# A change to a kernel

A Trainium2 kernel in Tile. Each change is traced through the code before it is run; then its result is given, and at the end why.

## The inputs

From the reference program:

~~~python
D_MODEL = 1024
BATCH = 1
SEQ = 512
DEPTH = 1
GRID_W = 64
CTX_LEN = 256
RET_HEADS = 4
RET_DK = 128
RET_DV = 128
RET_CHUNK = 128
GLA_HEADS = 4
GLA_DK = 64
GLA_DV = 128
GLA_RANK = 16
GLA_TAU = 16.0
GLA_CHUNK = 64
RET_WIDTH = RET_HEADS * RET_DV
GLA_WIDTH = GLA_HEADS * GLA_DV
D_MIX = RET_WIDTH + GLA_WIDTH
D_FF = 2816
N_MOD = 9
ROPE_BASE = 10000.0
EPS = 1e-6
IN_WIDTHS = (RET_HEADS * RET_DK, RET_HEADS * RET_DK, RET_WIDTH, RET_WIDTH,
             GLA_HEADS * GLA_DK, GLA_HEADS * GLA_DK, GLA_WIDTH, GLA_WIDTH, GLA_RANK, GLA_RANK)
IN_COLS = sum(IN_WIDTHS)
IN_SPLITS = tuple(int(v) for v in np.cumsum(IN_WIDTHS)[:-1])
N_ATTN_HEADS = 8
HEAD_DIM = 64
ATTN_WIDTH = N_ATTN_HEADS * HEAD_DIM
N_RG_BLOCKS = 8
RG_WIDTH = 512
RG_BLOCK = RG_WIDTH // N_RG_BLOCKS
MIX_WIDTH = ATTN_WIDTH + RG_WIDTH
IN_COLS_2 = 3 * ATTN_WIDTH + 2 * RG_WIDTH
DILATED_PATTERNS = ((128, 1), (512, 4), (2048, 16))
BAND_BLOCK = 64
ROPE_THETA = 10000.0
CONV_WIDTH = 4
RG_C = 8.0
def setup_inputs(seed=0):
    out = dict(first_inputs(seed))
    for name, value in second_inputs(seed + 1).items():
        if name != "x":
            out[name + "_2"] = value
    return out
def setup_inputs(seed=0):
    import zlib
    import numpy as np
    out = dict(_drawn_inputs(seed))
    spreads = {}
    factors = {'norm1_w': 5.843,
     'ret_norm_w': 6.61,
     'gla_norm_w': 6.976,
     'norm3_w': 6.271,
     'rg_a_b_2': 8.0,
     'rg_x_b_2': 8.0,
     'norm_cross_g_2': 8.0,
     'norm_mem_g_2': 6.988,
     'norm_mlp_g_2': 5.491}
    for name, (base, spread) in spreads.items():
        noise = np.random.default_rng([zlib.crc32(name.encode()), seed]).standard_normal(out[name].shape)
        drawn = base * np.exp(spread * noise) if base else spread * noise
        out[name] = jnp.asarray(drawn.astype(out[name].dtype))
    for name, factor in factors.items():
        out[name] = (out[name] * factor).astype(out[name].dtype)
    return out
~~~

## The kernel

This version passes the check below. Parts that the changes do not touch are left out, as marked.

~~~python
import math
from contextlib import ExitStack
import numpy as np
import concourse.bass as bass
import concourse.tile as tile
from concourse import mybir
from concourse.masks import make_identity
from concourse._compat import with_exitstack
F32 = mybir.dt.float32
F32R = mybir.dt.float32r
I32 = mybir.dt.int32
U8 = mybir.dt.uint8
AF = mybir.ActivationFunctionType
ALU = mybir.AluOpType
P = 128
D = 1024
NK = D // P
NL = 512
NC = 256
DFF = 2816
NF = DFF // P
DFF2 = 4096
EPS = 1e-6
FFN1_GROUPS = (6, 6, 5, 5)
FFN2_GROUPS = (8, 7, 7)
# ... lines 26 to 31 stand in the diff
FIRST = 7
MOST = {"as": 2, "at": 2, "gl": 2, "gs": 2, "gx": 2, "rs": 2, "cs": 2, "ctp": 2, "rgr": 2, "rgi": 2}
LEVELS = (1, 2, 4, 8, 16, 32)
VEC = {}
_n = 0
for _name, _w in (
    ("norm1_w", 8), ("norm2_w", 8), ("norm3_w", 8), ("final_norm_w", 8),
# ... lines 39 to 46 left out
class View:
# ... lines 48 to 53 left out
    def __getitem__(self, key):
        return self._with(lambda ap: ap[key], self._probe()[key])
# ... lines 56 to 65 left out
    def bitcast(self, dtype):
        return self._with(lambda ap: ap.bitcast(dtype), self._probe())
# ... lines 68 to 72 left out
class Planned(View):
    STRETCH = 256
    def __init__(self, make, key, dtype, shape):
        n = max(1, shape[1] // self.STRETCH) if len(shape) == 2 and key[0] != "pp" else 1
        super().__init__(self, (), tuple(shape), tuple(range(n)))
        self.make, self.key, self.dtype, self.got = make, key, dtype, None
        self.keys = (key,)
        self.writer, self.readers = [None] * n, [[] for _ in range(n)]
        self.first = self.last = None
        self.left = 0
    def __getitem__(self, key):
        v = super().__getitem__(key)
        if len(self.parts) > 1 and isinstance(key, tuple) and len(key) == 2 and isinstance(key[1], slice):
            at = range(self.shape[1])[key[1]]
# ... lines 87 to 93 left out
class Engine:
    def __init__(self, plan, name, engine):
        self._plan, self._name, self._engine = plan, name, engine
    def __getattr__(self, method):
        def call(*args, **kwargs):
            self._plan.add(self._name, self._engine, method, args, kwargs)
        return call
TABLES = {
    AF.Exp: (0, 6), AF.Tanh: (0, 2, 8, 10, 11, 18), AF.Sigmoid: (2,), AF.Silu: (18,), AF.Sin: (9, 18),
    AF.Sqrt: (3,), AF.Ln: (5, 6), AF.Gelu_apprx_tanh: (11,),
}
class Plan:
    HOP = 130
    HOPS = {("PE", "ACT"): 190, ("PE", "DVE"): 190, ("DVE", "PE"): 250, ("ACT", "PE"): 250}
    CHAIN = 130
# ... lines 109 to 116 stand in the diff
        self.caps[(pool.name, tag)] = bufs - spare
        t = Planned(lambda: pool.tile(shape, dtype, tag=tag, name=name, bufs=bufs), (pool.name, tag), dtype, shape)
        if most:
            t.keys += (("kind", kind),)
            self.caps[t.keys[1]] = most
        return t
    def add(self, name, engine, method, args, kwargs):
        outs = [args[0]] + ([kwargs["accum_out"]] if "accum_out" in kwargs else [])
        outs = [x for x in outs if isinstance(x, View)]
        ins = [x for x in list(args[1:]) + [v for k, v in kwargs.items() if k != "accum_out"] if isinstance(x, View)]
        i = len(self.ops)
        deps = set()
        for x in ins:
            deps.update(x.tile.writer[p] for p in x.parts)
        for x in outs:
            for p in x.parts:
                deps.add(x.tile.writer[p])
                deps.update(x.tile.readers[p])
        for x in ins:
            for p in x.parts:
                x.tile.readers[p].append(i)
# ... lines 138 to 140 left out
        deps.discard(None)
        deps.discard(i)
        tiles = {x.tile for x in ins + outs}
        for t in tiles:
            t.left += 1
            t.last = i
            if t.first is None:
                t.first = i
        func = None
# ... lines 150 to 156 stand in the diff
        if name == "PE":
            n = cols(args[0])
            rhs = args[2] if method == "matmul" else args[1]
            if method == "matmul" and rhs.tile.dtype == F32R and n >= 256:
                self.warm = True
                return 0.422 * n
            part = 1 if args[0].shape[0] != 64 else 0.75 if n == 64 else 0.53
# ... lines 164 to 170 stand in the diff
        if name == "ACT":
            return 93 + 0.833 * n + 93 * sum(isinstance(kwargs.get(k), View) for k in ("bias", "scale", "accum_out"))
        if name == "POOL":
            return 150 + 2.1 * n
        if method == "reciprocal":
            return 60 + 6.3 * n
        if method == "tensor_tensor_reduce":
            return 330 + 1.04 * n
        pointers = sum(isinstance(x, View) and x.shape == (128, 1) for x in args[1:])
        fast = method in ("tensor_copy", "tensor_scalar", "memset") and not any(x.tile.key[0] == "pp" for x in ins)
        return 66 + (0.53 if fast else 1.04) * n + 60 * pointers
    def issue(self):
        ops, n = self.ops, len(self.ops)
        waiting = [len(o[5]) for o in ops]
        after = [[] for _ in ops]
        for i, o in enumerate(ops):
            for d in o[5]:
                after[d].append(i)
        ready = [0.0] * n
        load = {}
        for key, cap in self.caps.items():
            load[key] = np.zeros(n + 1, np.int32)
        seen = set()
        for o in ops:
            for t in o[6]:
                if t not in seen:
                    seen.add(t)
                    for key in t.keys:
                        load[key][t.first : t.last + 1] += 1
        for key, v in load.items():
            assert v.max() <= self.caps[key], f"{key}: {v.max()} tiles at once for {self.caps[key]} places"
        free = {key: [0.0] * cap for key, cap in self.caps.items()}
        engines = sorted({o[0] for o in ops})
        avail = {e: [] for e in engines}
        for i in range(n):
            if waiting[i] == 0:
                avail[ops[i][0]].append(i)
# ... lines 208 to 214 left out
        def allowed(i):
            when = 0.0
            need = {}
            for t in ops[i][6]:
                if t not in ahead:
                    for key in t.keys:
                        k, first = need.get(key, (0, 0))
                        need[key] = k + 1, max(first, t.first)
            for key, (k, first) in need.items():
                if len(free[key]) < k:
                    return None
                if first > oldest and load[key][oldest:first].max() + k > self.caps[key]:
                    return None
                when = max(when, sorted(free[key])[k - 1])
            return when
        def pick(e):
            t0, choice = None, None
            cand = []
            for i in avail[e]:
                if i > oldest + self.WINDOW:
                    continue
                w = allowed(i)
                if w is not None:
                    cand.append((max(ready[i], w, clock[e]), i))
            if not cand:
                return None
            first = min(c[0] for c in cand)
# ... lines 242 to 247 stand in the diff
            if e == "ACT":
                stay = [c for c in now if ops[c[1]][8] is None or table in ops[c[1]][8]]
                old = min(now, key=lambda c: c[1])
                if stay and not (first - ready[old[1]] > self.PATIENCE):
                    now = stay
            c = min(now, key=lambda c: c[1])
            return c
        while oldest < n:
            for e in list(stale):
                best[e] = pick(e)
# ... lines 258 to 270 stand in the diff
            start[i] = t0
            stale.add(e)
            for t in tiles:
                begins = t not in ahead
                if begins:
                    for key in t.keys:
                        free[key].remove(min(free[key]))
                        if t.first > oldest:
                            load[key][oldest : t.first] += 1
                    ahead[t] = oldest
                left[t] -= 1
                if left[t] == 0:
                    for key in t.keys:
                        free[key].append(landed + self.HOP)
                        load[key][max(oldest, ahead[t]) : t.last + 1] -= 1
                    stale.update(engines)
                elif begins:
                    stale.update(engines)
            for j in after[i]:
                waiting[j] -= 1
                same = ops[j][0] == e
                hop = (0 if e in ("SP", "PE") else self.CHAIN) if same else self.HOPS.get((e, ops[j][0]), self.HOP)
                ready[j] = max(ready[j], landed + hop)
                if waiting[j] == 0:
                    avail[ops[j][0]].append(j)
                    stale.add(ops[j][0])
# ... lines 297 to 302 left out
        for i in order:
            name, engine, method, args, kwargs, _, tiles = ops[i][:7]
            begun = {t.key for t in tiles if t.got is None}
            args = [x.real() if isinstance(x, View) else x for x in args]
            kwargs = {k: x.real() if isinstance(x, View) else x for k, x in kwargs.items()}
            ins = getattr(engine, method)(*args, **kwargs).ins
            behind = {previous[key].name for key in (name, *begun) if key in previous}
# ... lines 310 to 316 left out
def tile_two_blocks(ctx: ExitStack, tc: tile.TileContext, a: dict, out: bass.AP, dbg=None):
    nc = tc.nc
    dbg = dbg or {}
    plan = Plan(tc)
    V, S_, G, T = (plan.engine(x, y) for x, y in (("DVE", nc.vector), ("ACT", nc.scalar), ("POOL", nc.gpsimd), ("PE", nc.tensor)))
    sync = plan.engine("SP", nc.sync)
    cp = ctx.enter_context(tc.tile_pool(name="cp", bufs=1))
    wp = ctx.enter_context(tc.tile_pool(name="wp", bufs=2))
    sp = ctx.enter_context(tc.tile_pool(name="sp", bufs=SLOTS))
    tp = ctx.enter_context(tc.tile_pool(name="tp", bufs=2))
    pp = ctx.enter_context(tc.tile_pool(name="pp", bufs=8, space=bass.MemoryType.PSUM))
    counter = [0]
    def fresh(base):
        counter[0] += 1
        return f"{base}_{counter[0]}"
    def slot(base="s"):
        return plan.tile(sp, [P, 512], F32, "s", fresh(base), SLOTS)
    def slotr(base="r"):
        return plan.tile(sp, [P, 512], F32R, "s", fresh(base), SLOTS)
# ... lines 336 to 339 left out
    def bank(base="p"):
        return plan.tile(pp, [P, 512], F32, "ps", fresh(base), 8, 0, base, MOST.get(base, 0))
    def wide4(base="w4"):
        return plan.tile(tp, [P, 1024], F32, "w4", fresh(base), 4)
    def small(cols, base="c", dt=F32):
        return plan.tile(cp, [P, cols], dt, fresh("t_" + base), fresh(base), 1)
# ... lines 346 to 348 left out
    ident = small(P, "ident")
    make_identity(nc, ident.handle())
    wide = small(P, "wide")
    V.memset(wide, 1.0)
    ones = wide[:, :1]
    vec = small(NVEC, "vec")
    sync.dma_start(vec, a["vecs"])
# ... lines 356 to 365 stand in the diff
        lo = plan.tile(wp, [P, 1024], F32R, "wl", fresh("wl"), WBUFS)
        split(hi[:, :cols], lo[:, :cols], raw[:, :cols], by)
        return hi, lo
    def split(dst_hi, dst_lo, src, by=V):
        S_.activation(dst_hi, src, AF.Copy)
        by.tensor_tensor(dst_lo, src, dst_hi.bitcast(F32), op=ALU.subtract)
    def product(dst, x, y, start=True, stop=True):
        T.matmul(dst, x[0], y[0], start=start, stop=False)
        T.matmul(dst, x[0], y[1], start=False, stop=False)
        T.matmul(dst, x[1], y[0], start=False, stop=stop)
    def gemm(outs, lhs, rhs):
        n = len(lhs)
        for k in range(n):
            for s, o in enumerate(outs):
                T.matmul(o, lhs[k][0], rhs[s][k][0], start=(k == 0), stop=False)
                T.matmul(o, lhs[k][0], rhs[s][k][1], start=False, stop=False)
        for k in range(n):
            for s, o in enumerate(outs):
                T.matmul(o, lhs[k][1], rhs[s][k][0], start=False, stop=(k == n - 1))
# ... lines 385 to 388 left out
    def wspare(ap, width=P):
        raw, parts = wraw(ap, 1024), []
        for i in range(2):
            two = slotr("sh"), slotr("sl")
            split(*two, raw[:, 512 * i : 512 * i + 512])
            parts += wcols(two, 512 // width, width)
        return parts
    def sumsq(parts, add=True, base="ss", by=V):
        n = parts[0][0].shape[-1]
        terms = []
        for i, (x, sc) in enumerate(parts):
            q = slot(base)[:, :n]
            S_.activation(q, x, AF.Square, scale=sc)
            if add and terms and i + 1 < len(parts):
                by.tensor_tensor(terms[0], terms[0], q, op=ALU.add)
            else:
                terms.append(q)
        return terms
    def colsum(terms, dst):
        n = terms[0].shape[-1] // P
        for t in range(n):
            for i, q in enumerate(terms):
                T.matmul(dst[:, t : t + 1], q[:, t * P : (t + 1) * P], ones, start=(i == 0), stop=(i == len(terms) - 1))
# ... lines 412 to 427 stand in the diff
            T.matmul(dst[:, t * P : (t + 1) * P], y[:, t : t + 1].to_broadcast([P, P]), ident, start=True, stop=True)
    def rstd(views, by=V):
        n = views[0].shape[-1]
# ... lines 431 to 436 stand in the diff
        spread(rstd(views, by), n // P, rb)
        return rb[:, :n]
    def factors(y, *scales):
        rb = bank("rb")
        spread(y, 4, rb)
        made = [slot("fac") for _ in scales]
        for t, sc in zip(made, scales):
            S_.activation(t, rb, AF.Copy, scale=sc)
        return made
    class Stream:
        def __init__(self, n, x):
            self.n, self.x, self.h = n, x, None
        def room(self):
            if self.n == 512:
                self.h = [(slotr("hh"), slotr("hl")) for _ in range(NK)]
            else:
                two = [slotr("h2") for _ in range(NK)]
                self.h = [(t[:, :NC], t[:, NC:]) for t in two]
# ... lines 455 to 458 left out
    def fill(st, a, b, rb, gain, shift):
        for k in range(NK):
            h = slot("h")[:, : b - a]
            V.scalar_tensor_tensor(h, st.x[k][:, a:b], gain(k), rb, op0=ALU.mult, op1=ALU.mult)
# ... lines 463 to 465 left out
    def renorm(gain, shift):
        def f(span):
# ... lines 468 to 470 left out
            fill(st, a, b, rms_rstd([x[:, a:b] for x in st.x]), gain(st), shift(st))
        return f
    def carry(gain):
        def f(o):
            if o == 0:
                lat.room()
            hi, lo = lat.h[o]
            S_.activation(hi, lat.x[o], AF.Copy, scale=gain(o))
            V.scalar_tensor_tensor(lo, lat.x[o], gain(o), hi.bitcast(F32), op0=ALU.mult, op1=ALU.subtract)
# ... lines 480 to 482 left out
    def gemm_span(lhs, span, pairs):
        st, a, b = span
        po = bank()[:, : b - a]
        gemm([po], lhs, [cutp(pairs, a, b)])
        return po
    def project(lhs, pairs_of, update, streams, after=None, each=None):
        whole = [(st, 0, st.n) for st in streams]
        for o in range(NK if after is None else NK - TAIL):
            ps = [bank()[:, : st.n] for st in streams]
# ... lines 492 to 503 left out
    def spans_of(streams):
        lat = streams[0]
        return [(lat, 0, 256), (lat, 256, 512), *((st, 0, st.n) for st in streams[1:])]
    def load(n, name, ap):
        per = 512 // n
        t = [slot(name) for _ in range(NK // per)]
        for k, x in enumerate(t):
            sync.dma_start(x, ap[:, per * k : per * k + per])
        return Stream(n, [t[k // per][:, (k % per) * n : (k % per + 1) * n] for k in range(NK)])
    mod = [[[small(1, "mod") for _ in range(NK)] for _ in range(2)] for c in range(2)]
    mod += [[small(NK, "mod") for _ in range(2 if c < 5 else 1)] for c in range(2, 9)]
# ... lines 515 to 527 stand in the diff
        t = small(8, "gain")
        V.tensor_scalar(t, mod[c][s], 1.0, None, op0=ALU.add)
        V.tensor_mul(t, t, col(name, 0, 8))
        return lambda k: t[:, k : k + 1]
    def shift_of(c, s):
        return lambda k: mod[c][s][:, k : k + 1]
    def half_gate(c, s):
        t = small(8, "gate")
        V.tensor_scalar(t, mod[c][s], 0.5, None, op0=ALU.mult)
        return lambda k: t[:, k : k + 1]
    dp = ctx.enter_context(tc.tile_pool(name="dp", bufs=1, space=bass.MemoryType.DRAM))
    md = plan.tile(dp, [P, 4, NL], F32, "md", "md", 1)
    def memory():
        mem.room()
        for k in range(NK):
            hi, lo = mem.h[k]
            gain = col("norm_mem_g_2", k)
            S_.activation(hi, mem.x[k], AF.Copy, scale=gain)
            V.scalar_tensor_tensor(lo, mem.x[k], gain, hi.bitcast(F32), op0=ALU.mult, op1=ALU.subtract)
        ck2 = [slot("ck") for _ in range(2)]
        for u in range(4):
# ... lines 549 to 555 stand in the diff
            V.tensor_mul(ck2[u // 2][:, (u % 2) * NC : (u % 2 + 1) * NC], po, memf[:, :NC])
            yield
        cv = [slot("cv") for _ in range(2)]
        for u in range(2):
            w = wspare(a["w_cv"][u][:, :1024], 256) + wspare(a["w_cv"][u][:, 1024:], 256)
            for m in range(2):
                po = bank()[:, :256]
                tok_major(w, mem.h, m, po)
                S_.activation(cv[m][:, u * 256 : (u + 1) * 256], po, AF.Copy, scale=y[:, m : m + 1])
# ... lines 565 to 573 stand in the diff
        for k in range(NK):
            gain, b = small(1, "gain"), mod[0][s][k]
            ada_first(1, s, k, junk)
            V.scalar_tensor_tensor(gain, mod[1][s][k], 1.0, col("norm1_w", k), op0=ALU.add, op1=ALU.mult)
            ada_first(0, s, k, junk)
            x = slot("xn")[:, : st.n]
            V.tensor_mul(x, st.x[k], rb)
            hi, lo = st.h[k]
            S_.activation(hi, x, AF.Identity, scale=gain, bias=b)
            S_.activation(x, x, AF.Identity, scale=gain, bias=b)
            V.tensor_sub(lo, x, hi.bitcast(F32))
            yield
    def conditions(s):
        t = wide4("cond")
# ... lines 588 to 601 stand in the diff
            T.matmul(sums[i], ups[i][k][0], lat.h[k][0], start=(k == 0), stop=False)
            T.matmul(sums[i], ups[i][k][0], lat.h[k][1], start=False, stop=False)
            T.matmul(sums[i], ups[i][k][1], lat.h[k][0], start=False, stop=(k == NK - 1))
    for k in range(NK):
        next(normal)
        for i in range(len(ups)):
            begin(i, k)
        for i in range(len(ups), min(FIRST, k + 2)):
# ... lines 610 to 619 stand in the diff
            if st not in made:
                made[st] = f(0 if st is lat else 1)
            return made[st]
        return get
    def log1p_exp_neg(x, cols):
        t = [small(cols, "l1p") for _ in range(6)]
        xa, n, r, e, z, s = t
        V.tensor_scalar(xa, x, -1.0, None, op0=ALU.mult)
        V.tensor_tensor(xa, xa, x, op=ALU.min)
        V.tensor_scalar(xa, xa, -87.0, None, op0=ALU.max)
        big = 12582912.0
        V.tensor_scalar(n, xa, 1.4426950408889634, big, op0=ALU.mult, op1=ALU.add)
# ... lines 632 to 638 left out
        V.tensor_scalar(n, n, 127.0, 8388608.0, op0=ALU.add, op1=ALU.mult)
        bits = small(cols, "bits", I32)
        V.tensor_copy(bits, n)
        V.tensor_mul(e, e, bits.bitcast(F32))
        V.tensor_scalar(z, e, 2.0, None, op0=ALU.add)
# ... lines 644 to 650 left out
        V.scalar_tensor_tensor(s, z, 2.0, s, op0=ALU.mult, op1=ALU.mult)
        return s
    def swiglu(streams, up, down, groups, gate, side=None, after=None, each=None, begun=(), ahead=0):
        f0, first = 0, ahead
        for g, F in enumerate(groups):
            hid = {st: [] for st in streams}
            def finish(span, t, hi, lo, p1, p3):
                _, x, y = span
# ... lines 659 to 661 left out
            def some(f, part):
                act = {st: slot("act") for st in part}
                for st in part:
                    if st.n == 512:
                        hid[st].append((slotr("hi"), slotr("lo")))
                    else:
                        t2 = slotr("hid")
                        hid[st].append((t2[:, :NC], t2[:, NC:]))
# ... lines 670 to 672 left out
                if g == 0 and f < LEAD and not first:
# ... lines 674 to 678 left out
                for j, w in enumerate(ws):
                    if not ps[j]:
                        ps[j] = [bank()[:, : st.n] for st in part]
# ... lines 682 to 685 left out
            for f in range(f0, f0 + F):
                some(f, streams[:1] if f < first else streams)
                if f == first - 1:
                    for e in range(first):
                        some(e, streams[1:])
                if side is not None:
                    side(f)
            def update(span, o, po):
                st, x, y = span
                V.scalar_tensor_tensor(st.x[o][:, x:y], po, gate(st)(o), st.x[o][:, x:y], op0=ALU.mult, op1=ALU.add)
# ... lines 696 to 709 stand in the diff
           renorm(per_stream(lambda s: gain_of("norm2_w", 4, s)), per_stream(lambda s: shift_of(3, s))), begun=sums, ahead=ALONE)
    for k in range(NK):
        dump(f"x1_{k}", lat.x[k])
        dump(f"c1_{k}", ctx_.x[k])
    hl_, hc_ = lat.h, ctx_.h
    xd = plan.tile(dp, [P, NK, NL], F32, "xd", "xd", 1)
    for k in range(NK):
        sync.dma_start(xd[:, k], xt[k])
    dec = small(8, "dec")
# ... lines 719 to 724 left out
    def fm(ap, with_ctx, evac):
        w = wcols(wload(ap))
        ps = [bank()] + ([bank()[:, :NC]] if with_ctx else [])
        if leading[0] > 0:
            leading[0] -= 1
            two = [ps[0], bank()]
            for i, span in enumerate(((0, 256), (256, 512))):
                gemm([two[i][:, :256]], w, [cutp(lat.h, *span)])
                evac(slice(*span), two[i][:, :256])
            if with_ctx:
                gemm([ps[1]], w, [ctx_.h])
                evac(None, ps[1])
            return
        gemm(ps, w, [lat.h] + ([ctx_.h] if with_ctx else []))
# ... lines 739 to 741 left out
    def keep(dst, scale=1.0, dst_c=None):
        def f(sl, po):
            if sl is None:
                S_.activation(dst_c, po, AF.Copy)
            else:
                S_.activation(dst[:, sl], po, AF.Copy, scale=scale)
        return f
    def times(dst, factor):
        return lambda sl, po: V.tensor_mul(dst[:, sl], po, factor[:, sl])
# ... lines 751 to 753 left out
    fm(a["w_rank"], True, keep(rank_l, 1.0, rank_c[:, :NC]))
# ... lines 755 to 758 left out
    onec = small(8, "onec")
    V.memset(onec, 1.0)
    lvl = plan.tile(sp, [P, 2048], U8, "s", "lvl", SLOTS)
    lvl = [lvl[:, i * NC : (i + 1) * NC] for i in range(len(LEVELS))]
# ... lines 763 to 767 left out
    gq = [slot("gq") for _ in range(2)]
    gk = [slot("gk") for _ in range(2)]
    gkc2 = slot("gkc")
    gkc = [gkc2[:, i * NC : (i + 1) * NC] for i in range(2)]
# ... lines 772 to 774 left out
    def log_gate(zdir, ft, h, n, c):
        base = 32 * zdir
        pz = bank("pz")[:, :n]
        T.matmul(pz, gw[base : base + 16, ft * P : (ft + 1) * P], h[base : base + 16, :n], start=True, stop=True)
        b = col("gla_gate_b_b" if zdir else "gla_gate_b_f", ft)
        e = slot("ge")[:, :n]
        S_.activation(e, pz, AF.Abs, bias=b)
        S_.activation(e, e, AF.Exp, scale=-1.0)
        S_.activation(e, e, AF.Ln, bias=1.0)
        g = slot("gg")[:, :n]
        V.tensor_scalar(g, pz, b, 0.0, op0=ALU.add, op1=ALU.min)
# ... lines 786 to 791 left out
    cum_l = [[log_gate(z, ft, rank_l, NL, slot("gc")) for z in range(2)] for ft in range(2)]
    cum_c = []
    for ft in range(2):
        c2 = slot("gcc")
        cum_c.append([log_gate(z, ft, rank_c, NC, c2[:, z * NC : (z + 1) * NC]) for z in range(2)])
    def value_units(ap, dst):
        for u in range(2):
            w = wwide(ap[u])
            for t in range(6):
                po = bank()[:, :256]
# ... lines 802 to 805 left out
                S_.activation(dst[t][:, u * 256 : (u + 1) * 256], po, AF.Copy)
    def value_pairs(ap):
        w, made = wwide(ap), []
        for t in range(6):
            po, two = bank()[:, :256], slotr("gv")
# ... lines 811 to 814 left out
            made.append((two[:, :256], two[:, 256:]))
            split(*made[-1], po)
        return made
    zmul = [None] * 8
    stat = plan.tile(cp, [P, 32], F32, "mstat", "mstat", 1)
    i16 = 1.0 / 16.0
    def head_out(h, o_ps, kind):
        sq = slot("osq")
        S_.activation(sq, o_ps, AF.Square)
        o = slot("o")
        S_.activation(o, o_ps, AF.Copy)
        zmul[h] = o
        return sq
    def head_stats(h, sq):
        st = bank("ost")
# ... lines 830 to 832 left out
    for ft in range(2):
# ... lines 834 to 837 left out
        fa = plan.tile(tp, [P, 6, 8], F32, "fa", fresh("fa"), 2)
        A128Q, A128K, A256Q, A256K, AXQF, AXQB = range(6)
        fc = plan.tile(tp, [P, 2, 4], F32, "fc", fresh("fc"), 2)
# ... lines 841 to 849 left out
        def scan(dst, src):
            n = src.shape[-1]
            V.tensor_tensor_scan(dst, onec[:, :n], src, 0.0, ALU.mult, ALU.add)
# ... lines 853 to 860 left out
        S_.activation(fa, fa, AF.Exp, scale=i16)
        S_.activation(fc, fc, AF.Exp, scale=i16)
        def c64(x):
            return x.rearrange("p (c t) -> p c t", t=64)
        def to_edge(cum, n, edge, e):
            V.tensor_sub(c64(e), c64(cum)[:, :, edge : edge + 1].to_broadcast([P, n // 64, 64]), c64(cum))
            S_.activation(e, e, AF.Exp, scale=i16)
            return e
        def decay(cum, n):
            e = slot("dc")[:, :n]
            S_.activation(e, cum, AF.Exp, scale=i16)
# ... lines 872 to 875 left out
        QF, QB = scaled(q, decay(bf, NL)), scaled(q, decay(bb, NL))
        KF, KB = scaled(k, to_edge(bf, NL, 63, slot("ed"))), scaled(k, to_edge(bb, NL, 0, slot("ed")))
        kx = slot("kx")
        KCF, KCB = scaled(kc, to_edge(cf, NC, 63, kx[:, :NC])), scaled(kc, to_edge(cb, NC, 0, kx[:, NC:]))
        def far(dst, src, f, c0, c1):
            V.tensor_tensor(c64(dst)[:, c0:c1], c64(src)[:, c0:c1],
# ... lines 882 to 897 left out
        over = wide4("over")
        low, high = slice(0, 64), slice(64, 128)
        for of, ob, o in ((XQF, XQB, over[:, :NL]), (KCF, KCB, over[:, NL : NL + NC])):
# ... lines 901 to 903 left out
        ctxk, ctxq = (KCF, over[:, NL : NL + NC]), (XQF, over[:, :NL])
        pg = [[slot("pg") for _ in range(4)] for _ in range(2)]
        q2 = slot("q2")
        S_.activation(q2, q, AF.Copy, scale=2.0)
        po = [bank("go") for _ in range(2)]
        def blocks(dst, x, y, r):
            for t in range(4):
                for s in range(2):
                    c = slice(t * P + 64 * s, t * P + 64 * s + 64)
                    T.matmul(dst[64 * s : 64 * s + 64, 64 * t : 64 * t + 64], x[r, c], y[r, c], start=True, stop=True)
# ... lines 914 to 939 left out
        for li, h in enumerate(LEVELS):
# ... lines 941 to 946 left out
            rb = b_[:, :, 1, 0:1].to_broadcast([P, nb, h])
# ... lines 948 to 960 left out
        for hh in range(2):
            h = 2 * ft + hh
            for t in range(4):
                for s in range(2):
                    rows, c = slice(64 * s, 64 * s + 64), slice(hh * NC + 64 * t, hh * NC + 64 * t + 64)
# ... lines 966 to 1007 left out
        V.tensor_reduce(mu, v3, axis=mybir.AxisListType.X, op=ALU.add)
        V.tensor_scalar(mu, mu, -1.0 / P, None, op0=ALU.mult)
        V.tensor_tensor(v3, v3, mu.unsqueeze(2).to_broadcast([P, 4, P]), op=ALU.add)
# ... lines 1011 to 1013 left out
    V.tensor_scalar(twice, ident, 1.0, None, op0=ALU.add)
# ... lines 1015 to 1055 left out
    for h in range(8):
        rb = bank("orb")
# ... lines 1058 to 1060 left out
    def projection(name, pairs, gate, after=None, each=None, nk=NK):
        def update(span, o, po):
            _, x, y = span
# ... lines 1064 to 1069 left out
    lat.x = xt = [slot("x") for _ in range(NK)]
# ... lines 1071 to 1103 left out
    V.tensor_scalar(ang, ang, invf, None, op0=ALU.mult)
# ... lines 1105 to 1122 left out
    V.tensor_scalar(psin, psin, sgn, None, op0=ALU.mult)
# ... lines 1124 to 1159 left out
    V.tensor_scalar(sp4, sp4, 4.0, None, op0=ALU.mult)
# ... lines 1161 to 1172 left out
    def attend(hp):
        pt = []
        for hh in range(2):
            r = slice(64 * hh, 64 * hh + 64)
            for i in range(4):
                ps = bank("as")
                q, (k, lo) = aq[hp][hh][:, i * P : (i + 1) * P], ak[hp]
                T.matmul(ps, q, k[hh], start=True, stop=False)
                T.matmul(ps, q[r], lo[r], start=False, stop=True)
                sm = slot("asm")
                mx = plan.tile(tp, [P, 1], F32, "mx", fresh("mx"), 4)
                dn = plan.tile(tp, [P, 1], F32, "dn", fresh("dn"), 4)
                V.tensor_tensor_reduce(sm, ps, lnc[i], -1.0, 3.0e38, ALU.add, ALU.min, accum_out=mx)
                S_.activation(sm, sm, AF.Exp, scale=-1.0, bias=mx, accum_out=dn)
                V.reciprocal(dn, dn)
                G.tensor_tensor(sm, sm, dn.to_broadcast([P, NL]), op=ALU.mult)
                pq = bank("at")
                for j in range(4):
                    T.transpose(pq[:, j * P : (j + 1) * P], sm[:, j * P : (j + 1) * P], ident)
                pt.append(slot("pt"))
                S_.activation(pt[-1], pq, AF.Copy)
        po = bank("ao")
        for i in range(4):
            for j in range(4):
                for hh in range(2):
                    h = 2 * hp + hh
                    T.matmul(po[64 * hh : 64 * hh + 64, i * P : (i + 1) * P], av[j][:, h * 64 : h * 64 + 64],
                             pt[4 * hh + i][:, j * P : (j + 1) * P], start=(j == 0), stop=(j == 3))
        o = slot("aov")
        S_.activation(o, po, AF.Copy)
# ... lines 1203 to 1205 left out
    def recur(*tiles):
        made = []
        for i in tiles:
            rgw = slot("rgw")
            sync.dma_start(rgw, a["rg_w"][:, i])
            for z in range(2):
                c = 4 * z + i
                pr, pi = bank("rgr"), bank("rgi")
                T.matmul(pr, rgw[:, (2 * z) * P : (2 * z + 1) * P], uc[i], start=True, stop=True)
                T.matmul(pi, rgw[:, (2 * z + 1) * P : (2 * z + 2) * P], uc[i], start=True, stop=True)
# ... lines 1216 to 1218 left out
                G.tensor_tensor(i_, i_, uc[i], op=ALU.mult)
                made.append((i, z, c, r_, i_, slot("rg_a")))
        for i, z, c, r_, i_, a_ in made:
            S_.activation(a_, r_, AF.Exp, scale=sp8[:, c : c + 1])
            S_.activation(r_, r_, AF.Tanh, scale=sp4[:, c : c + 1])
        for i, z, c, r_, i_, a_ in made:
# ... lines 1225 to 1265 left out
    ck2, cv = [slot("ck") for _ in range(2)], [slot("cv") for _ in range(2)]
    for i, t in enumerate(ck2 + cv):
        sync.dma_start(t, md[:, i])
    ck = [ck2[i // 2][:, (i % 2) * NC : (i % 2 + 1) * NC] for i in range(4)]
    cq = [slot("cq") for _ in range(4)]
    (crossf,) = factors(rstd(xt), 128.0 ** -0.5)
# ... lines 1272 to 1274 left out
    for h in range(4):
        pt = []
        for i in range(4):
            ps = bank("cs")[:, :NC]
            T.matmul(ps, cq[h][:, i * P : (i + 1) * P], ck[h], start=True, stop=True)
            mx = plan.tile(tp, [P, 1], F32, "mx", fresh("mx"), 4)
            dn = plan.tile(tp, [P, 1], F32, "dn", fresh("dn"), 4)
            V.tensor_reduce(mx, ps, axis=mybir.AxisListType.X, op=ALU.max)
            V.tensor_scalar(mx, mx, -1.0, None, op0=ALU.mult)
            sm = slot("csm")[:, :NC]
            S_.activation(sm, ps, AF.Exp, bias=mx, accum_out=dn)
            V.reciprocal(dn, dn)
            G.tensor_tensor(sm, sm, dn.to_broadcast([P, NC]), op=ALU.mult)
            pq = bank("ctp")
            for j in range(2):
                T.transpose(pq[:, j * P : (j + 1) * P], sm[:, j * P : (j + 1) * P], ident)
            pt.append(slot("cpt")[:, :NC])
            S_.activation(pt[-1], pq[:, :NC], AF.Copy)
        po = bank("co")
        for i in range(4):
            for j in range(2):
                T.matmul(po[:, i * P : (i + 1) * P], cv[j][:, h * P : (h + 1) * P], pt[i][:, j * P : (j + 1) * P],
                         start=(j == 0), stop=(j == 1))
        o = slot("cov")
        S_.activation(o, po, AF.Copy)
        mix.append(pair(o))
# ... lines 1301 to 1303 left out
    def last_norm(span):
        _, x, y = span
        rb = rms_rstd([t[:, x:y] for t in lat.x])
        for k in range(NK):
            o = slot("out")[:, : y - x]
            V.scalar_tensor_tensor(o, lat.x[k][:, x:y], col("norm_final_g_2", k), rb, op0=ALU.mult, op1=ALU.mult)
            sync.dma_start(out[:, k, x:y], o)
    (mlpf,) = factors(rstd(xt), 1.0)
    f0 = 0
    for g, F in enumerate(MLP_GROUPS):
        hid = []
        for f in range(f0, f0 + F):
            t, pr = slot("mact"), (slotr("hi"), slotr("lo"))
            def ev_m(sl, pl):
                V.scalar_tensor_tensor(t, pl, 0.0, mlpf, op0=ALU.max, op1=ALU.mult)
                S_.activation(t, t, AF.Square)
                split(*pr, t)
            fm(a["mlp_up"][f], False, ev_m)
            hid.append(pr)
        def update(span, o, po):
            _, x, y = span
            V.tensor_add(lat.x[o][:, x:y], po, lat.x[o][:, x:y])
        project(lambda o: wcols(wload(a[f"mlp_dn{g}"][o], F * P), F), lambda st: hid, update, [lat],
                last_norm if g == len(MLP_GROUPS) - 1 else None)
        f0 += F
    plan.issue()
def _units(w):
    k, m = w.shape
    t = w.reshape(k // P, P, m // P, P)
    return np.ascontiguousarray(t.transpose(2, 1, 0, 3)).reshape(m // P, P, k)
def _wide(w, width=256):
    k, m = w.shape
    t = w.reshape(k // P, P, m // width, width)
    return np.ascontiguousarray(t.transpose(2, 1, 0, 3)).reshape(m // width, P, (k // P) * width)
def _cols(v):
    return v.reshape(-1, P).T
def _fm(x):
    n, f = x.shape
    return np.ascontiguousarray(x.T.reshape(f // P, P, n).transpose(1, 0, 2))
def _constants():
    f32 = np.float32
    c = {}
    i = np.arange(NL)
    p = np.arange(P)
    freqs = (10000.0 ** (-np.arange(32, dtype=np.float64) / 32)).astype(f32)
    ang = np.zeros((P, NL), f32)
    row, colm = (i // 64).astype(f32), (i % 64).astype(f32)
    for b in range(2):
        src = row if b == 0 else colm
        for half in range(2):
            ang[64 * b + 32 * half : 64 * b + 32 * half + 32] = freqs[:, None] * src[None, :]
# ... lines 1355 to 1362 left out
    c["levels"] = np.stack([(x >= h) & (x < 2 * h) for h in LEVELS], axis=1).astype(f32).reshape(P, 64 * len(LEVELS))
    cm = np.ones((P, NL), f32)
    cm[:, ::64] = 0.0
    c["chunk_mask"] = cm
    d = np.abs(i[:, None] - i[None, :])
    cnt = (d <= 64).astype(np.int64) + ((d <= 256) & (d % 4 == 0)) + ((d <= 1024) & (d % 16 == 0))
    lc = np.where(cnt > 0, np.log(np.maximum(cnt, 1).astype(np.float64)), -1e30).astype(f32)
    c["log_count"] = np.ascontiguousarray(lc.reshape(4, P, NL).transpose(1, 0, 2))
    return c
def _arrange(inputs):
# ... lines 1373 to 1379 stand in the diff
        vecs[:, o : o + w] = v
    for name in ("norm1_w", "norm2_w", "norm3_w", "final_norm_w", "norm_mix_g_2", "norm_cross_g_2", "norm_mem_g_2",
                 "norm_mlp_g_2", "norm_final_g_2", "ada_b", "ret_norm_w", "gla_norm_w", "gla_gate_b_f",
                 "gla_gate_b_b", "conv_w_2", "conv_b_2", "rg_a_b_2", "rg_x_b_2", "rg_lambda_2"):
        put(name, _cols(g[name]))
    put("ret_decay", np.concatenate([g["ret_decay_f"][0], g["ret_decay_b"][0]])[None, :])
    r["cond"] = np.ascontiguousarray(np.broadcast_to(np.concatenate([g["c"][0], g["c_ctx"]])[None, :], (P, 2 * D)))
    r["vecs"] = vecs
    r["positions"] = np.ascontiguousarray(np.broadcast_to(g["positions_2"].reshape(1, NL), (P, NL)))
    w = g["ada_w"][0].reshape(D, 9, D)
    r["ada_w"] = np.ascontiguousarray(w.transpose(1, 2, 0)).reshape(9, NK, P, D)
    def ffn(pre, w1, w3, w2, groups):
        if w3 is not None:
            r[pre + "_up"] = np.ascontiguousarray(
                np.stack([_units(w1), _units(w3)], axis=1)).reshape(2 * NF, P, D)
# ... lines 1395 to 1408 left out
    rank = np.zeros((D, P), f32)
# ... lines 1410 to 1429 left out
    r["rg_w"] = rg.reshape(P, 4, 512)
    return r
def kernel(**inputs):
    import concourse.bacc as _bacc
    import concourse.tile as _tile
    from concourse import mybir as _mybir
    from concourse.bass_utils import run_bass_kernel_spmd as _run
# ... lines 1437 to 1443 left out
    out = nc.dram_tensor("out_0_dram", (P, NK, NL), _mybir.dt.float32, kind="ExternalOutput").ap()
# ... lines 1445 to 1448 left out
    return np.ascontiguousarray(got.transpose(2, 1, 0)).reshape(1, NL, D)
~~~

## The check

Each version is built for the chip and then run in the instruction-level simulator with its race detector on. The run must end, and the outputs must be finite and agree with the reference within bounds. A version can fail by a data race, a semaphore race, a deadlock, NaN or inf, wrong values, a read of memory that it has not written, or a refusal by the build. The simulator fills memory that was never written with NaN and refuses most reads of bytes that still belong to an earlier tile. Tile gives a tile its slot at its first write; tiles of one tag take their slots in the order in which the code first writes them, while other ready work may be reordered; a deadlock over slots is found when the kernel is built.

## Change 1, to the kernel above

~~~diff
--- before.py
+++ after.py
@@ -26,6 +26,8 @@
 MLP_GROUPS = (8, 8, 8, 8)
 SLOTS = 60
 WBUFS = 5
+RAWS = 4
+ARAWS = 2
 TAIL = 3
 LEAD = 2
 ALONE = 6
@@ -109,8 +111,18 @@
     SWITCH = 1300
     PATIENCE = 6000
     YIELD = 0.3
+    RUSH = 200
+    LANDING = 2000
     def __init__(self, tc):
-        self.tc, self.ops, self.caps, self.warm = tc, [], {}, False
+        self.tc, self.ops, self.caps, self.warm, self.urgent = tc, [], {}, False, False
+    def hurry(self):
+        plan = self
+        class Hurry:
+            def __enter__(self):
+                plan.urgent = True
+            def __exit__(self, *_):
+                plan.urgent = False
+        return Hurry()
     def engine(self, name, engine):
         return Engine(self, name, engine)
     def tile(self, pool, shape, dtype, tag, name, bufs, spare=0, kind=None, most=0):
@@ -150,7 +162,7 @@
         if name == "ACT":
             func = TABLES.get(kwargs.get("func", args[2] if len(args) > 2 else None))
         cost = self.cost(name, method, args, kwargs, outs, ins)
-        self.ops.append((name, engine, method, args, kwargs, deps, tiles, cost, func))
+        self.ops.append((name, engine, method, args, kwargs, deps, tiles, cost, func, self.urgent))
     def cost(self, name, method, args, kwargs, outs, ins):
         def cols(x):
             return int(np.prod(x.shape[1:]))
@@ -164,7 +176,7 @@
             if method == "transpose":
                 part = 0.5
             return part * max(1.69 * n * (1 if self.warm else 2), 213.0 if n < 64 else 107.0)
-        if name == "SP":
+        if method == "dma_start":
             x = outs[0] if outs else ins[0]
             return int(np.prod(x.shape)) * 4 / 360.0 + 50
         n = max(cols(x) for x in outs)
@@ -242,6 +254,9 @@
             if e in ("DVE", "ACT"):
                 i = min(c[1] for c in cand if c[0] <= first + 1.0)
                 soon = [c for c in cand if c[1] < i and c[0] - first <= self.YIELD * ops[i][7]]
+                rush = [c for c in cand if ops[c[1]][9] and c[0] - first <= self.RUSH]
+                if rush:
+                    return min(rush)
                 if soon:
                     first = min(soon, key=lambda c: c[1])[0]
             now = [c for c in cand if c[0] <= first + 1.0]
@@ -258,13 +273,13 @@
             stale.clear()
             e, c = min(((e, c) for e, c in best.items() if c is not None), key=lambda x: (x[1][0], x[1][1]))
             t0, i = c
-            name, engine, method, args, kwargs, deps, tiles, cost, func = ops[i]
+            name, engine, method, args, kwargs, deps, tiles, cost, func, _ = ops[i]
             if func is not None and table not in func:
                 table = func[0]
                 t0 += self.SWITCH
             end = t0 + cost
             clock[e] = end
-            landed = end + (2000 if e == "SP" else 0)
+            landed = end + (self.LANDING if method == "dma_start" else 0)
             avail[e].remove(i)
             done[i] = True
             order.append(i)
@@ -356,10 +371,12 @@
     def col(name, i=0, n=1):
         o, w = VEC[name]
         return vec[:, o + i : o + i + n]
-    def wraw(ap, cols):
-        raw = plan.tile(wp, [P, 1024], F32, "wr", fresh("wr"), 6)
-        sync.dma_start(raw[:, :cols], ap)
+    def wraw(ap, cols, queue=sync, tag="wr", n=RAWS):
+        raw = plan.tile(wp, [P, 1024], F32, tag, fresh(tag), n)
+        queue.dma_start(raw[:, :cols], ap)
         return raw
+    def araw(c, j):
+        return wraw(a["ada_w"][c, j], 1024, G, "wa", ARAWS)
     def wload(ap, cols=1024, by=V):
         raw = wraw(ap, cols)
         hi = plan.tile(wp, [P, 1024], F32R, "wh", fresh("wh"), WBUFS)
@@ -412,16 +429,18 @@
     def rsqrt(m, cols):
         y = plan.tile(tp, [P, 32], F32, "rs_y", fresh("rsy"), 2)[:, :cols]
         t = plan.tile(tp, [P, 32], F32, "rs_t", fresh("rst"), 2)[:, :cols]
-        V.tensor_scalar(y.bitcast(I32), m.bitcast(I32), 1, None, op0=ALU.logical_shift_right)
-        V.tensor_scalar(y.bitcast(I32), y.bitcast(I32), -1, 0x5F3759DF, op0=ALU.mult, op1=ALU.add)
-        for _ in range(3):
-            V.tensor_mul(t, y, y)
-            V.scalar_tensor_tensor(t, t, -0.5, m, op0=ALU.mult, op1=ALU.mult)
-            V.scalar_tensor_tensor(y, t, 1.5, y, op0=ALU.add, op1=ALU.mult)
+        with plan.hurry():
+            V.tensor_scalar(y.bitcast(I32), m.bitcast(I32), 1, None, op0=ALU.logical_shift_right)
+            V.tensor_scalar(y.bitcast(I32), y.bitcast(I32), -1, 0x5F3759DF, op0=ALU.mult, op1=ALU.add)
+            for _ in range(3):
+                V.tensor_mul(t, y, y)
+                V.scalar_tensor_tensor(t, t, -0.5, m, op0=ALU.mult, op1=ALU.mult)
+                V.scalar_tensor_tensor(y, t, 1.5, y, op0=ALU.add, op1=ALU.mult)
         return y
     def mean_eps(src, cols, scale):
         m = plan.tile(tp, [P, 32], F32, "rs_m", fresh("rsm"), 2)[:, :cols]
-        V.tensor_scalar(m, src, scale, EPS, op0=ALU.mult, op1=ALU.add)
+        with plan.hurry():
+            V.tensor_scalar(m, src, scale, EPS, op0=ALU.mult, op1=ALU.add)
         return m
     def spread(y, n, dst):
         for t in range(n):
@@ -431,6 +450,11 @@
         st = bank("st")
         colsum(sumsq([(x, 1.0) for x in views], by=by), st)
         return rsqrt(mean_eps(st[:, : n // P], n // P, 1.0 / D), n // P)
+    def rstd_rows(ap, n):
+        ss, junk = small(n // P, "ss"), wide4("junk")
+        for t in range(n // P):
+            S_.activation(junk, wraw(ap[t], 1024), AF.Square, accum_out=ss[:, t : t + 1])
+        return rsqrt(mean_eps(ss, n // P, 1.0 / D), n // P)
     def rms_rstd(views, by=V):
         n = views[0].shape[-1]
         rb = bank("rb")
@@ -515,13 +539,13 @@
     def ada(c, sets):
         junk = wide4("junk")
         for j in range(NK):
-            w = wraw(a["ada_w"][c, j], 1024)
+            w = araw(c, j)
             for s in sets:
                 V.tensor_tensor_reduce(junk, w, cond[s], 1.0, col("ada_b", NK * c + j), ALU.mult, ALU.add,
                                        accum_out=mod[c][s][:, j : j + 1])
             yield
     def ada_first(c, s, k, junk):
-        w = wraw(a["ada_w"][c, k], 1024)
+        w = araw(c, k)
         V.tensor_tensor_reduce(junk, w, cond[s], 1.0, col("ada_b", NK * c + k), ALU.mult, ALU.add,
                                accum_out=mod[c][s][k])
     def gain_of(name, c, s):
@@ -549,7 +573,7 @@
             po = bank()[:, :NC]
             gemm([po], wspare(a["w_ck"][u]), [mem.h])
             if u == 0:
-                y = rstd(mem.x)
+                y = rstd_rows(a["mem"], NC)
                 rb, memf = bank("rb"), slot("fac")
                 spread(y, 2, rb)
                 S_.activation(memf[:, :NC], rb[:, :NC], AF.Copy)
@@ -565,9 +589,12 @@
             yield
         for i, t in enumerate(ck2 + cv):
             sync.dma_start(md[:, i], t)
-    def first_norm(st):
-        rb = slot("rbs")[:, : st.n]
-        S_.activation(rb, rms_rstd(st.x), AF.Copy)
+    def first_factor(n, rows):
+        rb, made = bank("rb"), slot("rbs")[:, :n]
+        spread(rstd_rows(rows, n), n // P, rb)
+        S_.activation(made, rb[:, :n], AF.Copy)
+        return made
+    def first_norm(st, rb):
         s = 0 if st is lat else 1
         junk = wide4("junk")
         st.room()
@@ -588,14 +615,11 @@
         sync.dma_start(t, a["cond"][:, 1024 * s : 1024 * s + 1024])
         S_.activation(t, t, AF.Silu)
         return t
-    cond = [conditions(0), None]
+    latf = first_factor(NL, a["x"])
     lat = load(NL, "x", a["xT"])
     xt = lat.x
-    mem = load(NC, "mem", a["memT"])
-    early = memory()
-    for _ in range(2):
-        next(early)
-    normal = first_norm(lat)
+    cond = [conditions(0), None]
+    normal = first_norm(lat, latf)
     sums, ups = [], []
     def begin(i, *ks):
         for k in ks:
@@ -610,10 +634,9 @@
             ups.append(wcols(wload(a["ffn1_up"][i])) if i < WBUFS else wspare(a["ffn1_up"][i]))
             sums.append(bank())
             begin(i, *range(k + 1))
-    for _ in early:
-        pass
-    ctx_ = load(NC, "ctx", a["ctxT"])
-    cond[1] = conditions(1)
+    mem = load(NC, "mem", a["memT"])
+    early = memory()
+    ctx_ = Stream(NC, None)
     def per_stream(f):
         made = {}
         def get(st):
@@ -696,14 +719,22 @@
             project(lambda o: wcols(wload(down[g][o], F * P), F), lambda st: hid[st], update, streams,
                     after if g == len(groups) - 1 else None, each if g == len(groups) - 1 else None)
             f0 += F
-    normal = first_norm(ctx_)
+    def second_norm():
+        ctx_.x = load(NC, "ctx", a["ctxT"]).x
+        factor = first_factor(NC, a["ctx"])
+        cond[1] = conditions(1)
+        yield from first_norm(ctx_, factor)
+    normal = second_norm()
     rest = (step for c in range(2, 9) for step in ada(c, (0, 1) if c < 5 else (0,)))
     def ffn1_side(f):
-        if f < 4:
+        if f < 2:
+            for _ in range(3 + f):
+                next(early, None)
+        elif f < ALONE:
             for _ in range(2):
                 next(normal, None)
-        else:
-            for _ in range(4 if f < 6 else 3):
+        if f >= ALONE - 2:
+            for _ in range(4):
                 next(rest, None)
     swiglu([lat, ctx_], a["ffn1_up"], [a[f"ffn1_dn{g}"] for g in range(len(FFN1_GROUPS))], FFN1_GROUPS,
            per_stream(lambda s: half_gate(2, s)), ffn1_side,
@@ -1373,7 +1404,8 @@
     f32 = np.float32
     g = {k: np.asarray(v) for k, v in inputs.items()}
     r = _constants()
-    r["xT"], r["ctxT"], r["memT"] = _fm(g["x"][0]), _fm(g["ctx"][0]), _fm(g["mem_2"][0])
+    for name, key in (("x", "x"), ("ctx", "ctx"), ("mem", "mem_2")):
+        r[name], r[name + "T"] = g[key][0].reshape(-1, P, D), _fm(g[key][0])
     vecs = np.zeros((P, NVEC), f32)
     def put(name, v):
         o, w = VEC[name]
~~~

### Trace

1. Hunks in order.
- Constants: `RAWS = 4`, `ARAWS = 2`.
- `Plan`: adds `RUSH`, `LANDING`, `urgent` and `hurry()`; op tuples gain a tenth field; the DMA cost and landing tests become `method == "dma_start"`; `pick` gains a rush branch.
- `wraw` takes a queue, tag and count; `araw` loads through `G` into tag `wa`.
- `rsqrt` and `mean_eps` run under `hurry`.
- New `rstd_rows`: touches `small` tag `ss`, `wide4`, and `wr`.
- `ada` and `ada_first` use `araw`.
- `memory` uses `rstd_rows(a["mem"], NC)`.
- `first_norm` takes `rb`; `first_factor` touches a bank and an `rbs` slot.
- The start is reordered: `memory` no longer runs first, and `ctx_` becomes `Stream(NC, None)`.
- `second_norm` is new, and `ffn1_side` has a new distribution of generator steps.
- `_arrange` adds `x`, `ctx` and `mem` in row layout.

2. Scheduler tuple. `self.ops.append((..., func, self.urgent))` has ten fields, and the unpack `tiles, cost, func, _ = ops[i]` names ten. `ops[i][7]`, `[8]` and `[9]` are cost, func and urgent. `min(rush)` returns a `(time, i)` tuple, the same form as `c`. The branch only picks among ready and allowed ops, so it alters order and not dependences. Closed.

3. Space for raw weights. Before, tag `wr` had 6 places of 4 KiB. Now `wr` has 4 and `wa` has 2: again 24 KiB per partition. The `ss` tiles add only a few small columns. No space fault arises here.

4. Is a DMA on `G` legal? `araw` does `queue.dma_start(raw[:, :cols], ap)`, from DRAM to SBUF, F32 to F32, with no transpose. The Trainium skill says plain DMAs may be issued from GpSimd (the DMA page). Tile supplies the waits. `V.tensor_tensor_reduce(junk, w, ...)` is the reader of `w`, in a later op. Closed.

5. `rstd_rows` values. For n=512, t=0..3: `wraw(ap[t], 1024)` loads [128, 1024] rows from `r["x"]`, shaped (4, 128, 1024) by `g[key][0].reshape(-1, P, D)`. `Square` with `accum_out=ss[:, t:t+1]` sums over the free dimension, so partition p holds token 128t+p. The old path wrote `dst[:, t : t + 1]` from `q[:, t*P:(t+1)*P]` against `ones`, also one token per partition. The layouts agree, the scale is 1/D in both, and `ss` is fully written by the loop. `junk` is overwritten by successive ScalarE ops, which Plan chains through writer dependences. For n=256, t=0..1 is enough. Whether `a` holds the new names depends on omitted lines of `kernel`; nothing printed contradicts it.

6. `first_factor`. `spread(..., n // P, rb)` writes columns 0..n-1 of the bank, and `made` copies `rb[:, :n]`. `first_norm` multiplies `st.x[k]` by `rb`, both of width n. For the latent stream, `latf` is emitted before `load`, and `normal = first_norm(lat, latf)` only starts at `next(normal)`, after `cond` exists. Closed.

7. `memory` trip count. It yields once per u in `range(4)`, and the printed `yield` after the cv work comes twice if it lies in the u loop of two: six yields, then the `md` stores on the seventh `next`. `ffn1_side` gives 3 at f=0 and 4 at f=1, so seven. The stores are emitted before `t` reads of `md` much later. Closed.

8. `rest` trip count. c=2..8 gives 7 × 8 = 56 steps. Now 4 are taken at each f ≥ 4, over f=4..21: 72, enough. Group 0 (F=6, f=0..5) ends with `project`, whose gate reads `mod[2][s]`: f=4 and f=5 give 8 steps, exactly c=2, before that `project`. `cond[1]` is made at the first `next` of `second_norm`, at f=2, before `ada(2, (0, 1))` runs at f=4. Closed.

9. Context normalisation against its first reader. `first_norm` calls `st.room()`, then yields once after each k, with `hi, lo = st.h[k]` written just before that yield. Steps per side call: `elif f < ALONE:` with `for _ in range(2)`:
- f=2: k=0, 1 written.
- f=3: k=2, 3.
- f=4: k=4, 5.
- f=5: k=6, 7.
Before the change `if f < 4` gave k=0..7 at f=0..3, so all eight were written by the end of f=3.

10. When is `ctx_.h` first read? The call passes `ahead=ALONE`, so `first` is 6. In `swiglu`'s loop the body order is: `some(f, streams[:1] if f < first else streams)`; then `if f == first - 1:` with `for e in range(first): some(e, streams[1:])`; then `side(f)`. At f=5:
- `some(5, [lat])`.
- Since 5 == 6 - 1, `some(0..5, [ctx_])`.
- Only afterwards `side(5)`, which writes k=6 and 7.
So when the six context units are emitted, `ctx_.h[0..5]` are written and `ctx_.h[6]` and `ctx_.h[7]` are tiles from `room()` with no writer at all.

11. Does `some` read all eight k there? Its matmul lines are left out, but it takes `ws` and allocates `ps[j] = [bank()[:, : st.n] for st in part]`. `gemm` runs `for k in range(n)` with `n = len(lhs)`, reading `rhs[s][k][0]` and `[1]`. The up weights are units of 1024 rows, so n=8, and k=6, 7 of the stream's h are needed for every unit. No printed line defers these matmuls past `side(5)`.

12. Could the planner move the writes ahead of the reads? In `Plan.add`, a reader takes `x.tile.writer[p]`, here `None`, which is discarded; it then enters `readers`. The later ScalarE and VectorE writes do `deps.update(x.tile.readers[p])`. The writes are therefore held behind the reads on every schedule. The matmuls for k=6, 7 address tiles with no written bytes: fresh NaN-filled memory, or a slot still belonging to a previous tile.

13. Other places, briefly. Banks: `sums` starts with seven; `some(0)` finishes two before `side(0)`, leaving room for the memory path's bank and `rb`. `wide4`: `cond[0]`, `cond[1]`, the context junk and an `ada` junk make four; the rstd junk of `second_norm` ends before the context junk begins. Slot totals of tag `s` cannot be formed from the printed lines.

14. Weighing. The certain fault is step 10: context h tiles 6 and 7 are read by the first-FFN matmuls before anything has written them, and no reordering can repair it. A NaN would only follow from that same read, and a build refusal is possible if the builder itself objects to reading an unwritten tile. The forecast is a refused read of unwritten memory.

Verdict before the run: it reads memory that it has not written, or goes out of bounds (chance of passing: 5 in 100).

### Result

The version read memory that it had not written, or went out of bounds.

~~~text
RuntimeError: Attempt to read data for sbuf tensor h2_306_1225 (id: 283) accessed memory that's potentially conflicting with
  - sh_277_751 (line 130, id: 195)
~~~

## Trying a fix

Step 10 found it. In the message, h2_306_1225 is a context `h2` tile from `room()`, read before its first write; sh_277_751 is a `wspare` part that shares its memory. All eight `normal` steps must precede f=5: three each at f=2, 3 and 4 suffice.

~~~diff
--- before.py
+++ after.py
@@ -732,5 +732,5 @@
                 next(early, None)
         elif f < ALONE:
-            for _ in range(2):
+            for _ in range(3):
                 next(normal, None)
         if f >= ALONE - 2:
~~~

Steps per call become 3, 3, 2, so `ctx_.h[6]` and `ctx_.h[7]` get their writers in `side(4)`, before `some(e, streams[1:])` at f=5; the ninth call ends on the `None` default. Two tiles start one unit earlier, where the activation list is still short, so slots should suffice. No bank is added. The remaining risk is a race behind the Pool-queue loads that the refusal hid. Chance of passing: 85 in 100.

The patched version passed the check.

The run confirms the order; the patched version was not run on a chip. The patch cures the fault and gives up only the spread of context steps into f=5; calling `side(f)` before the context units would order them too, but was not run. "Two tiles start one unit earlier" is false: k=2, 4, 5, 6 and 7 do. "must precede f=5" is too strict: the steps need only precede `some(e, streams[1:])` there.

## Why change 1 failed

The deciding rule comes from the code: in `Plan.add` a read depends only on writes emitted before it, and a later write waits for that read. Emission order therefore fixes what a read sees. Before the change, `if f < 4` put all eight context steps ahead of the context units. A chip (not run) would multiply stale bytes into the context sums, so it would be harmed too.

The trace in hindsight. The forecast before the run was right. Steps 9, 10 and 12 decided it and hold. Recounted: 3 + 4 = 7 `next` calls cover six yields and the stores; 18 × 4 = 72 covers the 56 steps of `rest`. Step 1 is loose on one name: `ss` is not a tag, since `small` makes a fresh tag from `"t_" + base` at each call; nothing turned on it. Step 11 rested on left-out lines of `some`; the message and the repair support it. Of the two outcomes step 12 left open, the message shows the slot still holding another tile's bytes. Step 5's open point, the row-layout inputs, and step 13's unformed slot total are settled as far as the patched version goes, since it keeps those lines and passed.

To carry over. When a change moves generator steps between side calls, count the yields up to the trip where the consumer is emitted, and check whether the side call of that trip stands before or after the consumer.
